# Tidying the declarations: widths of the shared staging tiles in SBUF and the list of semaphores for the output stage and for settling

A Trainium2 kernel in raw Bass, reviewed for correctness before it was run.

## The reference

~~~python
import math
import jax, jax.numpy as jnp
from jax import lax
import numpy as np
D_MODEL = 2048
BATCH = 1
SEQ = 1024
DEPTH = 1
CHUNK = 64
D_MIX = D_MODEL
EPS = 1e-6
A_WIDTH = D_MIX // 4
A_GROUPS = 4
A_GDIM = A_WIDTH // A_GROUPS
A_BLOCK = 128
B_HEAD_DIM = 64
B_HEADS = (D_MIX // 2) // B_HEAD_DIM
B_KV_HEADS = 4
B_GQA = B_HEADS // B_KV_HEADS
B_WIDTH = B_HEADS * B_HEAD_DIM
B_KV_WIDTH = B_KV_HEADS * B_HEAD_DIM
WINDOW = 128
WIN_CHUNKS = WINDOW // CHUNK
BAND = WIN_CHUNKS * CHUNK
C_WIDTH = D_MIX - A_WIDTH - B_WIDTH
POOL_SIZES = (2, 4, 8, 16)
C_GROUPS = 4
C_GDIM = C_WIDTH // C_GROUPS
REL_BUCKETS = 32
REL_MAX_DIST = 128
IN_SIZES = (A_WIDTH, A_WIDTH, A_WIDTH,
            B_WIDTH, B_KV_WIDTH, B_KV_WIDTH, B_WIDTH,
            C_WIDTH, C_WIDTH)
D_IN = A_WIDTH * 3 + B_WIDTH * 2 + B_KV_WIDTH * 2 + C_WIDTH * 2
kernel_name = "hybrid_gmlp_swa_pool_streaming_encoder"
def _split_points():
    pts, acc = [], 0
    for s in IN_SIZES[:-1]:
        acc += s
        pts.append(acc)
    return pts
def _rmsnorm(x, g):
    x32 = x.astype(jnp.float32)
    y = x32 * lax.rsqrt(jnp.mean(x32 * x32, axis=-1, keepdims=True) + EPS)
    return (y * g.astype(jnp.float32)).astype(x.dtype)
def _layernorm(x, g, b):
    x32 = x.astype(jnp.float32)
    mu = jnp.mean(x32, axis=-1, keepdims=True)
    var = jnp.mean(jnp.square(x32 - mu), axis=-1, keepdims=True)
    y = (x32 - mu) * lax.rsqrt(var + EPS)
    return (y * g.astype(jnp.float32) + b.astype(jnp.float32)).astype(x.dtype)
def _t5_buckets(rel):
    nb = REL_BUCKETS // 2
    ret = (rel > 0).astype(np.int32) * nb
    n = np.abs(rel)
    max_exact = nb // 2
    large = max_exact + (np.log(np.maximum(n, 1).astype(np.float32) / max_exact)
                         / np.float32(math.log(REL_MAX_DIST / max_exact))
                         * (nb - max_exact)).astype(np.int32)
    large = np.minimum(large, nb - 1)
    return (ret + np.where(n < max_exact, n, large)).astype(np.int32)
def _spatial_gating(u, v, ln_g, ln_b, w_s, b_s):
    B, S, _ = u.shape
    u = jax.nn.gelu(u, approximate=False)
    v = _layernorm(jax.nn.gelu(v, approximate=False), ln_g, ln_b)
    v = v.reshape(B, S // A_BLOCK, A_BLOCK, A_GROUPS, A_GDIM)
    pos = np.arange(A_BLOCK) // CHUNK
    mask = jnp.asarray(pos[None, :] <= pos[:, None], dtype=w_s.dtype)
    mixed = jnp.einsum('gij,bnjgd->bnigd', w_s * mask[None], v)
    mixed = mixed + jnp.transpose(b_s)[None, None, :, :, None]
    return u * mixed.reshape(B, S, A_WIDTH)
def _band(t, n_chunks):
    B, S, H, D = t.shape
    pad = (WIN_CHUNKS - 1) * CHUNK
    tp = jnp.pad(t, ((0, 0), (pad, 0), (0, 0), (0, 0)))
    tp = tp.reshape(B, n_chunks + WIN_CHUNKS - 1, CHUNK, H, D)
    return jnp.concatenate([tp[:, i:i + n_chunks] for i in range(WIN_CHUNKS)], axis=2)
def _swa_sink_attention(q, k, v, sinks, rel_bias):
    B, S, _ = q.shape
    nC = S // CHUNK
    qb = q.reshape(B, nC, CHUNK, B_KV_HEADS, B_GQA, B_HEAD_DIM)
    kb = _band(k.reshape(B, S, B_KV_HEADS, B_HEAD_DIM), nC)
    vb = _band(v.reshape(B, S, B_KV_HEADS, B_HEAD_DIM), nC)
    logits = jnp.einsum('bcqkgd,bcjkd->bckgqj', qb, kb).astype(jnp.float32)
    logits = logits * (1.0 / math.sqrt(B_HEAD_DIM))
    qi = np.arange(CHUNK)[:, None]
    kj = np.arange(BAND)[None, :]
    buckets = _t5_buckets(kj - (WIN_CHUNKS - 1) * CHUNK - qi)
    bias = jnp.transpose(rel_bias.astype(jnp.float32)[buckets], (2, 0, 1))
    logits = logits + bias.reshape(B_KV_HEADS, B_GQA, CHUNK, BAND)[None, None]
    key_chunk = jnp.arange(nC)[:, None] - (WIN_CHUNKS - 1) + (jnp.arange(BAND) // CHUNK)[None, :]
    valid = (key_chunk >= 0)[None, :, None, None, None, :]
    logits = jnp.where(valid, logits, jnp.float32(-1e30))
    sink = sinks.astype(jnp.float32).reshape(B_KV_HEADS, B_GQA)[None, None, :, :, None, None]
    m = jnp.maximum(jnp.max(logits, axis=-1, keepdims=True), sink)
    p = jnp.exp(logits - m)
    p = p / (jnp.sum(p, axis=-1, keepdims=True) + jnp.exp(sink - m))
    out = jnp.einsum('bckgqj,bcjkd->bcqkgd', p.astype(v.dtype), vb)
    return out.reshape(B, S, B_WIDTH)
def _multiscale_pool(xc, w_pool, scale):
    B, S, _ = xc.shape
    xg = xc.reshape(B, S, C_GROUPS, C_GDIM).astype(jnp.float32)
    cs = jnp.pad(lax.cumsum(xg, axis=1), ((0, 0), (1, 0), (0, 0), (0, 0)))
    t = jnp.arange(1, S + 1, dtype=jnp.float32)
    outs = []
    for g, w in enumerate(POOL_SIZES):
        c = cs[:, :, g]
        upper = c[:, 1:]
        lower = jnp.pad(c, ((0, 0), (w - 1, 0), (0, 0)))[:, :S]
        cnt = jnp.minimum(t, jnp.float32(w))[None, :, None]
        outs.append((upper - lower) / cnt - xg[:, :, g])
    pooled = jnp.stack(outs, axis=2).astype(xc.dtype)
    y = jnp.einsum('bsgd,gde->bsge', pooled, w_pool).reshape(B, S, C_WIDTH)
    return y * scale
def setup_inputs(seed: int = 0) -> dict:
    key = jax.random.key(seed)
    ks = jax.random.split(key, 13)
    f32 = jnp.float32
    n = lambda k, shape: jax.random.normal(k, shape, dtype=f32)
    return {
        "x": n(ks[0], (BATCH, SEQ, D_MODEL)),
        "norm_g": 1.0 + 0.1 * n(ks[1], (DEPTH, D_MODEL)),
        "w_in": n(ks[2], (DEPTH, D_MODEL, D_IN)) * D_MODEL ** -0.5,
        "a_ln_g": 1.0 + 0.1 * n(ks[3], (DEPTH, A_WIDTH)),
        "a_ln_b": 0.1 * n(ks[4], (DEPTH, A_WIDTH)),
        "a_w_s": n(ks[5], (DEPTH, A_GROUPS, A_BLOCK, A_BLOCK)) * A_BLOCK ** -0.5,
        "a_b_s": 1.0 + 0.1 * n(ks[6], (DEPTH, A_GROUPS, A_BLOCK)),
        "b_sinks": n(ks[7], (DEPTH, B_HEADS)),
        "rel_bias": 0.5 * n(ks[8], (REL_BUCKETS, B_HEADS)),
        "c_w_pool": n(ks[9], (DEPTH, C_GROUPS, C_GDIM, C_GDIM)) * C_GDIM ** -0.5,
        "c_scale": 1.0 + 0.1 * n(ks[10], (DEPTH, C_WIDTH)),
        "w_out": n(ks[11], (DEPTH, D_MIX, D_MODEL)) * D_MIX ** -0.5,
        "final_g": 1.0 + 0.1 * n(ks[12], (D_MODEL,)),
    }
def reference(x, norm_g, w_in, a_ln_g, a_ln_b, a_w_s, a_b_s, b_sinks, rel_bias,
              c_w_pool, c_scale, w_out, final_g):
    pts = _split_points()
    for l in range(DEPTH):
        h = _rmsnorm(x, norm_g[l])
        proj = jnp.einsum('bsd,de->bse', h, w_in[l])
        ua, va, ga, q, k, v, gb, xc, gc = jnp.split(proj, pts, axis=-1)
        ya = _spatial_gating(ua, va, a_ln_g[l], a_ln_b[l], a_w_s[l], a_b_s[l])
        yb = _swa_sink_attention(q, k, v, b_sinks[l], rel_bias)
        yc = _multiscale_pool(xc, c_w_pool[l], c_scale[l])
        mix = jnp.concatenate([ya * jax.nn.silu(ga),
                               yb * jax.nn.silu(gb),
                               yc * jax.nn.silu(gc)], axis=-1)
        x = x + jnp.einsum('bse,ed->bsd', mix, w_out[l])
    return _rmsnorm(x, final_g)
_drawn_inputs = setup_inputs
def setup_inputs(seed=0):
    import zlib
    import numpy as np
    out = dict(_drawn_inputs(seed))
    spreads = {}
    factors = {'a_ln_g': 3.791,
     'a_ln_b': 3.707,
     'a_b_s': 2.991,
     'b_sinks': 33.159,
     'rel_bias': 3.246,
     'c_scale': 2.752}
    for name, (base, spread) in spreads.items():
        noise = np.random.default_rng([zlib.crc32(name.encode()), seed]).standard_normal(out[name].shape)
        drawn = base * np.exp(spread * noise) if base else spread * noise
        out[name] = __import__('jax').numpy.asarray(drawn.astype(out[name].dtype))
    for name, factor in factors.items():
        out[name] = (out[name] * factor).astype(out[name].dtype)
    return out
~~~

## The kernel before

This version passed the check below.

Parts that the change does not touch are left out, as marked.

~~~python
import math
from contextlib import ExitStack
import numpy as np
import concourse.bass as bass
from concourse import mybir
ALU = mybir.AluOpType
ACT = mybir.ActivationFunctionType
AX = mybir.AxisListType
F32 = mybir.dt.float32
F32R = mybir.dt.float32r
P = 128
SEQ, D = 1024, 2048
HALVES = 2
HS = SEQ // HALVES
ST = HS // P
KT = D // P
CHUNK = 64
HEADS, KV_HEADS, DH = 16, 4, 64
EPS = 1e-6
REL_BUCKETS, REL_MAX_DIST = 32, 128
COLS = 256
REL = 192
WINDOW = 3 * CHUNK
POOLS = (2, 4, 8, 16)
SQUARES_LAG = 6
HIST = 16
G_K, G_V, G_VA, G_Q, G_UA, G_GA, G_C, G_OUT, GROUPS = 0, 2, 4, 8, 24, 28, 32, 40, 56
G_LAST = GROUPS - 4
TOTAL = 2 * GROUPS + 4
N_OUTPUTS = 6
G_LN = G_Q + 4
GW = 2048
PIECES = 16
SLOT_S, SLOT_PT, SLOT_PV = 9, 10, 11
GATES = 20
T_TILES = 34
M_A, M_C = 8, 12
def t_index(g):
    return g if g < G_V else g - G_Q + 2
def gate_index(g):
    if g < G_UA:
        return (g - G_Q) // 2
    if g < G_C:
        return 8 + g - G_UA
    return 16 + (g - G_C) // 2
def is_t(g):
    return g < G_V or G_Q <= g < G_OUT
def is_gate(g):
    return (G_Q <= g < G_UA and g % 2 == 1) or G_UA <= g < G_C or (G_C <= g < G_OUT and g % 2 == 1)
def split_parts(G):
    return 4 if G < 2 else 2
def split_index(G, part):
    return 2 * part + G if G < 2 else 2 * (G - 2) + 8 + part
def x_load(kt):
    return kt if kt < 4 else 4 + (kt - 4) // 2
def wait_loaded(eng, raw_loaded, first_loaded, G, part):
    if G < 2:
        eng.wait_ge(first_loaded[4 * G + part], 16)
    else:
        eng.wait_ge(raw_loaded[G % 2], 16 * (G // 2))
def wait_output(eng, bank_done, group_done, half, u, st):
    end = (G_VA, G_Q, G_OUT + 4, G_OUT + 8, G_OUT + 12, GROUPS)[u]
    if half == 1 and u == N_OUTPUTS - 1:
        last, end = (1, end) if st < 2 else (3, end + 4)
    else:
        last = ST - 1
    if st == last:
        eng.wait_ge(group_done, GROUPS * half + end)
    else:
        eng.wait_ge(bank_done[st], N_OUTPUTS * half + u + 1)
def tile_heads(i):
    return 8 * (i // 4) + i % 4, 8 * (i // 4) + 4 + i % 4
def build(nc, x, x_t, w, norm_g, ln_g, ln_b, w_s, b_s, sinks, rel_bias, one_hot, inv_count, w_pool,
          c_scale, final_g, out):
    table = nc.dram_tensor("rel_table", [CHUNK, HEADS, REL], F32).ap()
    with ExitStack() as ctx:
        def sb(name, shape, dt=F32):
            return ctx.enter_context(nc.sbuf_tensor(name, shape, dt))
        def psum(name):
            return ctx.enter_context(nc.psum_tensor(name, [P, 512], F32))
        def sem(name):
            return ctx.enter_context(nc.semaphore(name))
        op_hi = sb("op_hi", [P, KT, HS], F32R)
        op_lo = sb("op_lo", [P, KT, HS], F32R)
        mix = sb("mix", [P, KT, HS])
        raw = sb("raw", [P, 2, GW])
        w_hi = sb("w_hi", [P, 2, GW], F32R)
        w_lo = sb("w_lo", [P, 2, GW], F32R)
        x_raw = sb("x_raw", [P, 2, HS])
        x_sq = sb("x_sq", [P, 2, HS])
        rstd_row = sb("rstd_row", [P, HS])
        k_hi = sb("k_hi", [P, KV_HEADS, CHUNK + HS], F32R)
        k_lo = sb("k_lo", [P, KV_HEADS, CHUNK + HS], F32R)
        v = sb("v", [P, ST, KV_HEADS * DH])
        v_prev = sb("v_prev", [P, ST, KV_HEADS * DH])
        probs = sb("probs", [P, 528])
        probs_t = sb("probs_t", [P, 528])
        q_t = sb("q_t", [P, 528])
        q_stack = sb("q_stack", [P, 2, HS], F32R)
        aux = sb("aux", [P, 528])
        norm_g_sb = sb("norm_g_sb", [P, KT])
        ln_g_sb = sb("ln_g_sb", [P, 512])
        ln_b_sb = sb("ln_b_sb", [P, 512])
        w_s_sb = sb("w_s_sb", [P, 4, P])
        b_s_sb = sb("b_s_sb", [P, 4, P])
        sink_sb = sb("sink_sb", [P, HEADS])
        rel_sb = sb("rel_sb", [REL_BUCKETS, HEADS])
        one_hot_sb = sb("one_hot_sb", [REL_BUCKETS, REL])
        table_sb = sb("table_sb", [HEADS, REL])
        bias = sb("bias", [P, HEADS, P])
        inv_sb = sb("inv_sb", [P, 4, HIST])
        w_pool_sb = sb("w_pool_sb", [P, 4, P])
        c_scale_sb = sb("c_scale_sb", [P, 4])
        final_g_sb = sb("final_g_sb", [P, D])
        ones = sb("ones", [P, P])
        ident = sb("ident", [P, P])
        hist = sb("hist", [P, 4, HIST])
        head_sum = sb("head_sum", [P, HIST])
        eps_sb = sb("eps_sb", [P, 1])
        root_row = sb("root_row", [P, 4])
        rstd_col = sb("rstd_col", [P, 4])
        root_ln = sb("root_ln", [P, 4])
        rstd_ln = sb("rstd_ln", [P, 4])
        bn = sb("bn", [P, 4, 6])
        mean_var = sb("mean_var", [P, 4, 2])
        row_max = sb("row_max", [P, 4])
        sink_d = sb("sink_d", [P, 4])
        sink_e = sb("sink_e", [P, 4])
        row_sum = sb("row_sum", [P, 4])
        row_inv = sb("row_inv", [P, 4])
        ssq = sb("ssq", [P, ST, 4])
        ssq_sum = sb("ssq_sum", [P, ST])
        root_y = sb("root_y", [P, ST])
        rstd_y = sb("rstd_y", [P, ST])
        pre, act = x_raw[:, 0, :], x_sq[:, 0, :]
        k_stage = (q_t, pre)
        residual = [probs, probs_t, q_t, aux]
        T = [psum(f"t_bank{i}") for i in range(2)]
        N = [psum(f"n_bank{i}") for i in range(4)]
        E = [psum(f"e_bank{i}") for i in range(2)]
        S_bank, PT_bank, O_bank = (N[0], N[3]), N[1], N[2]
        act_warm = sem("act_warm")
        raw_loaded = [sem(f"raw_loaded{i}") for i in range(2)]
        first_loaded = [sem(f"first_loaded{i}") for i in range(8)]
        hi_done, lo_done, group_done = sem("hi_done"), sem("lo_done"), sem("group_done")
        norm_g_loaded = sem("norm_g_loaded")
        x_loaded = [sem(f"x_loaded{i}") for i in range(x_load(KT - 1) + 1)]
        x_raw_loaded = [sem(f"x_raw_loaded{i}") for i in range(2)]
        bank_done = [sem(f"bank_done{i}") for i in range(ST)]
        x_hi_done, x_lo_done, x_sq_done, x_acc_done = (sem("x_hi_done"), sem("x_lo_done"), sem("x_sq_done"),
                                                       sem("x_acc_done"))
        x_read = sem("x_read")
        m_hi_done, m_lo_done = sem("m_hi_done"), sem("m_lo_done")
        consts_loaded, consts_set = sem("consts_loaded"), sem("consts_set")
        table_copied, table_stored, bias_loaded = sem("table_copied"), sem("table_stored"), sem("bias_loaded")
        stats_done, root_done, rstd_done = sem("stats_done"), sem("root_done"), sem("rstd_done")
        t_evac, v_evac, v_saved, va_evac = sem("t_evac"), sem("v_evac"), sem("v_saved"), sem("va_evac")
        v_ready = sem("v_ready")
        ln_var, ln_root, ln_done = sem("ln_var"), sem("ln_root"), sem("ln_done")
        q_hi_done, q_lo_done, k_hi_done, k_lo_done = (sem("q_hi_done"), sem("q_lo_done"), sem("k_hi_done"),
                                                      sem("k_lo_done"))
        k_saved = sem("k_saved")
        s_ready, shifted, exp_done, p_ready = sem("s_ready"), sem("shifted"), sem("exp_done"), sem("p_ready")
        pt_ready, pt_evac, o_ready, o_evac = sem("pt_ready"), sem("pt_evac"), sem("o_ready"), sem("o_evac")
        gate_fn, gate_used = sem("gate_fn"), sem("gate_used")
        sgu_ready, pool_in, pool_ready = sem("sgu_ready"), sem("pool_in"), sem("pool_ready")
        res_loaded = [sem(f"res_loaded{i}") for i in range(ST)]
        y_evac, y_scaled, y_inverted, ssq_done, ssq_summed, y_root, y_normed, y_stored = (sem("y_evac"), sem("y_scaled"), sem("y_inverted"), sem("ssq_done"), sem("ssq_summed"), sem("y_root"),
                                                        sem("y_normed"), sem("y_stored"))
        dve_settled, act_settled, pool_settled = sem("dve_settled"), sem("act_settled"), sem("pool_settled")
        block = ctx.enter_context(nc.Block())
        @block.sync
        def _(sp):
            def store(half, st):
                s0 = HS * half + P * st
                if half == 0:
                    sp.wait_ge(y_normed, st + 1)
                else:
                    sp.wait_ge(y_normed, ST + 2 * st + 2)
                    sp.wait_ge(y_scaled, 2 * st + 2)
                sp.dma_start(out[s0:s0 + P, :], mix[:, 4 * st:4 * st + 4, :].rearrange("p c d -> p (c d)")
                             ).then_inc(y_stored, 16)
            def store_last():
                st = ST - 1
                for c, done, count in ((2, y_normed, ST + 2 * st + 1), (0, y_scaled, 2 * st + 1),
                                       (3, y_normed, ST + 2 * st + 2), (1, y_scaled, 2 * st + 2)):
                    sp.wait_ge(done, count)
                    sp.dma_start(out[SEQ - P:SEQ, 512 * c:512 * c + 512], mix[:, 4 * st + c, :]
                                 ).then_inc(y_stored, 16)
            def load_group(G):
                sp.wait_ge(lo_done, split_index(G - 2, split_parts(G - 2) - 1) + 1)
                g = G % GROUPS if G < 2 * GROUPS else G % GROUPS + G_LAST
                sp.dma_start(raw[:, G % 2, :], w[g]).then_inc(raw_loaded[G % 2], 16)
            def load_first(G, part):
                sp.dma_start(raw[:, G, 512 * part:512 * part + 512], w[G, :, 512 * part:512 * part + 512]
                             ).then_inc(first_loaded[4 * G + part], 16)
            def load_x(kt, n):
                sp.dma_start(mix[:, kt:kt + n, :].rearrange("p k s -> p (k s)"),
                             x_t[0, kt // 4, :, HS * (kt % 4):HS * (kt % 4 + n)]).then_inc(x_loaded[x_load(kt)], 16)
            def rows(a, n):
                return bass.AP(a.tensor, 0, [[0, P], [1, n]])
            def load_constants():
                for dst, src in ((rel_sb[:], rel_bias), (one_hot_sb[:], one_hot), (sink_sb[:], rows(sinks, HEADS)),
                                 (ln_g_sb[:], rows(ln_g, 512)), (ln_b_sb[:], rows(ln_b, 512)),
                                 (w_s_sb[:].rearrange("p g i -> p (g i)"), w_s),
                                 (b_s_sb[:].rearrange("p g i -> p (g i)"), rows(b_s, 512)),
                                 (inv_sb[:].rearrange("p g i -> p (g i)"), rows(inv_count, 4 * HIST)),
                                 (w_pool_sb[:].rearrange("p g i -> p (g i)"), w_pool), (c_scale_sb[:], c_scale),
                                 (final_g_sb[:], rows(final_g, D))):
                    sp.dma_start(dst, src).then_inc(consts_loaded, 16)
            load_first(0, 0)
            sp.dma_start(norm_g_sb[:], norm_g).then_inc(norm_g_loaded, 16)
            for part in range(4):
                if part > 0:
                    load_first(0, part)
                n = 1 if part == 0 else 2
                for kt in range(4 * part, 4 * part + 4, n):
                    load_x(kt, n)
                load_first(1, part)
            for half in range(HALVES):
                for g in range(GROUPS + 4 * half):
                    G = GROUPS * half + g
                    if G + 2 < TOTAL:
                        load_group(G + 2)
                    if half == 0 and g == 1:
                        load_constants()
                    if half == 0 and g == G_VA:
                        sp.wait_ge(table_copied, 1)
                        sp.dma_start(table.rearrange("q h r -> h q r"),
                                     table_sb[:].unsqueeze(1).broadcast_to([HEADS, CHUNK, REL])).then_inc(table_stored, 16)
                        sp.wait_ge(table_stored, 16)
                        for q0 in (0, CHUNK):
                            sp.dma_start(bias[q0:q0 + CHUNK, :, :],
                                         bass.AP(table.tensor, 127 - CHUNK, [[HEADS * REL - 1, CHUNK], [REL, HEADS], [1, P]])
                                         ).then_inc(bias_loaded, 16)
                    if G_OUT <= g < GROUPS and g % 4 == 1:
                        c = (g - G_OUT) // 4
                        n = 4 * half + c
                        if c == 0:
                            sp.wait_ge(m_lo_done, KT * (half + 1))
                        else:
                            sp.wait_ge(y_evac, ST * n)
                        for st in range(ST):
                            s0 = HS * half + P * st
                            sp.dma_start(residual[st][:, 0:512], x[s0:s0 + P, 512 * c:512 * c + 512]
                                         ).then_inc(res_loaded[st], 16)
                    if half == 0 and g >= G_LAST:
                        for kt in range(4 * (g - G_LAST), 4 * (g - G_LAST) + 4):
                            if kt >= 2:
                                sp.wait_ge(x_lo_done, KT + kt - 1)
                                sp.wait_ge(x_sq_done, KT + kt - 1)
                            sp.dma_start(x_raw[:, kt % 2, :], x_t[1, kt // 4, :, HS * (kt % 4):HS * (kt % 4) + HS]
                                         ).then_inc(x_raw_loaded[kt % 2], 16)
                    if half == 1 and 1 <= g <= ST:
                        store(0, g - 1)
            for st in range(ST - 1):
                store(1, st)
            store_last()
            sp.wait_ge(y_stored, 16 * (2 * ST - 1 + 4))
        @block.gpsimd
        def _(pool):
            settled = [0]
            def settle(ins):
                settled[0] += 1
                ins.then_inc(pool_settled, 1)
                pool.wait_ge(pool_settled, settled[0])
            pool.memset(ones[:], 1.0).then_inc(consts_set, 1)
            pool.memset(eps_sb[:], EPS).then_inc(consts_set, 1)
            settle(pool.memset(ident[:], 0.0))
            pool.affine_select(out=ident[:], in_=ident[:], compare_op=ALU.not_equal, fill=1.0, base=0,
                               pattern=[[-1, P]], channel_multiplier=1).then_inc(consts_set, 1)
            for half in range(HALVES):
                for kt in range(1, KT):
                    pool.wait_ge(x_sq_done, KT * half + kt + 1)
                    pool.tensor_tensor(rstd_row[:], rstd_row[:], x_sq[:, kt % 2, :], ALU.add
                                       ).then_inc(x_acc_done, 1)
                    pool.wait_ge(x_acc_done, (KT - 1) * half + kt)
        @block.scalar
        def _(sc):
            def square_y(half, c, sts=range(ST)):
                for st in sts:
                    n = ST * (4 * half + c) + st
                    sc.wait_ge(y_evac, n + 1)
                    if n >= 1:
                        sc.wait_ge(ssq_done, n)
                    sc.activation(E[1][:], mix[:, 4 * st + c, :], ACT.Square,
                                  accum_out=ssq[:, st, c:c + 1]).then_inc(ssq_done, 1)
            def root_of_y(half):
                sc.wait_ge(ssq_summed, half + 1)
                sc.activation(root_y[:], ssq_sum[:], ACT.Sqrt, bias=eps_sb[:], scale=1.0 / D
                              ).then_inc(y_root, 1)
            def finish(st):
                col = slice(st, st + 1)
                sc.wait_ge(ssq_summed, 2 + st)
                sc.activation(root_y[:, col], ssq_sum[:, col], ACT.Sqrt, bias=eps_sb[:], scale=1.0 / D
                              ).then_inc(y_root, 1)
                sc.wait_ge(y_inverted, 2 + st)
                for c in range(2):
                    tile = mix[:, 4 * st + c, :]
                    sc.activation(tile, tile, ACT.Copy, scale=rstd_y[:, col]).then_inc(y_scaled, 1)
            def split_hi(G, parts=(0, 1)):
                for part in parts:
                    wait_loaded(sc, raw_loaded, first_loaded, G, part)
                    if G >= 2:
                        sc.wait_ge(group_done, G - 1)
                    width = GW // split_parts(G)
                    part = slice(width * part, width * part + width)
                    sc.activation(w_hi[:, G % 2, part], raw[:, G % 2, part], ACT.Copy).then_inc(hi_done, 1)
            def x_tile(half, kt):
                return mix[:, kt, :] if half == 0 else x_raw[:, kt % 2, :]
            def x_hi(half, kt):
                if half == 0:
                    sc.wait_ge(x_loaded[x_load(kt)], 16)
                else:
                    sc.wait_ge(x_raw_loaded[kt % 2], 16 * (kt // 2 + 1))
                    sc.wait_ge(group_done, G_LAST + kt // 4 + 1)
                sc.activation(op_hi[:, kt, :], x_tile(half, kt), ACT.Copy, scale=norm_g_sb[:, kt:kt + 1]
                              ).then_inc(x_hi_done, 1)
            def x_square(half, kt):
                src = x_tile(half, kt)
                if kt == 0:
                    if half == 1:
                        sc.wait_ge(t_evac, T_TILES)
                    sc.activation(rstd_row[:], src, ACT.Square).then_inc(x_sq_done, 1)
                else:
                    if kt >= 3:
                        sc.wait_ge(x_acc_done, (KT - 1) * half + kt - 2)
                    sc.activation(x_sq[:, kt % 2, :], src, ACT.Square).then_inc(x_sq_done, 1)
            def k_tile_hi(half, pair):
                if half == 1:
                    sc.wait_ge(k_saved, 2)
                sc.wait_ge(t_evac, T_TILES * half + pair + 1)
                for a in range(2):
                    for to in (a, 1 - a):
                        sc.activation(k_hi[64 * to:64 * to + 64, 2 * pair + a, CHUNK:CHUNK + HS],
                                      k_stage[pair][64 * a:64 * a + 64, 0:HS], ACT.Copy).then_inc(k_hi_done, 1)
            def q_tile_hi(half, i):
                n = 8 * half + i
                sc.wait_ge(t_evac, T_TILES * half + t_index(G_Q + 2 * i) + 1)
                if n >= 1:
                    sc.wait_ge(s_ready, 2 * n)
                for a in range(2):
                    rows = slice(64 * a, 64 * a + 64)
                    sc.activation(q_stack[rows, a, :], q_t[rows, 0:HS], ACT.Copy).then_inc(q_hi_done, 1)
            def mix_hi(half, kt):
                if kt < 12:
                    sc.wait_ge(x_read, 3 * half + kt // 4 + 1)
                else:
                    sc.wait_ge(group_done, GROUPS * half + G_OUT)
                sc.wait_ge(gate_used, GATES * (half + 1) - (1 if kt < KT - 1 else 0))
                sc.activation(op_hi[:, kt, :], mix[:, kt, :], ACT.Copy).then_inc(m_hi_done, 1)
            sc.wait_ge(consts_set, 1)
            sc.activation(root_ln[:], ones[:, 0:4], ACT.Copy).then_inc(act_warm, 1)
            for part in range(4):
                split_hi(0, (part,))
                if part == 0:
                    sc.wait_ge(norm_g_loaded, 16)
                for kt in range(4 * part, 4 * part + 4):
                    x_hi(0, kt)
                    if kt >= SQUARES_LAG:
                        x_square(0, kt - SQUARES_LAG)
                split_hi(1, (part,))
            sc.wait_ge(consts_set, 3)
            for half in range(HALVES):
                for g in range(GROUPS + 4 * half):
                    G = GROUPS * half + g
                    if g == G_VA:
                        sc.wait_ge(v_saved, half + 1)
                        for st in range(ST):
                            wait_output(sc, bank_done, group_done, half, 0, st)
                            sc.activation(v[:, st, :], N[st][:, 0:256], ACT.Copy, scale=rstd_col[:, st:st + 1]
                                          ).then_inc(v_evac, 1)
                    if g == G_Q:
                        if half == 1:
                            sc.wait_ge(y_stored, 16 * ST)
                        for st in range(ST):
                            wait_output(sc, bank_done, group_done, half, 1, st)
# ... lines 378 to 416 left out
                    if 0 <= n < PIECES:
                        m = PIECES * half + n
                        sc.wait_ge(pt_ready, m + 1)
                        if m >= 1:
                            sc.wait_ge(o_ready, m)
                        sc.activation(probs_t[:, 0:512], PT_bank[:], ACT.Copy).then_inc(pt_evac, 1)
                    n = g - 1 - SLOT_S
                    if 0 <= n < PIECES:
                        m = PIECES * half + n
                        sc.wait_ge(shifted, 2 * m + 2)
                        sc.activation(sink_e[:], sink_d[:], ACT.Exp).then_inc(exp_done, 1)
                        sc.activation(probs[:, 0:512], probs[:, 0:512], ACT.Exp).then_inc(exp_done, 1)
                    if g == G_OUT - 1:
                        for kt in range(KT - 1):
# ... lines 431 to 450 left out
        def _(ve):
            settled = [0]
            def settle(ins):
                settled[0] += 1
                ins.then_inc(dve_settled, 1)
                ve.wait_ge(dve_settled, settled[0])
            def split_lo(G, parts=(0, 1)):
                for part in parts:
# ... lines 459 to 478 left out
            def softmax_scores(half, n):
# ... lines 480 to 483 left out
                for c in range(2):
                    rows = slice(64 * c, 64 * c + 64)
                    for a in range(2):
                        last = ve.scalar_tensor_tensor(
                            out=probs[rows, 256 * a:256 * a + 256].rearrange("p (t s) -> p t s", t=2),
                            in0=S_bank[a][rows, 0:2 * WINDOW].rearrange("p (t s) -> p t s", t=2)[:, :, 64 * c:64 * c + P],
                            scalar=DH ** -0.5, in1=bias[rows, 2 * i + a, :].unsqueeze(1).broadcast_to([64, 2, P]),
                            op0=ALU.mult, op1=ALU.add)
                settle(last)
                if half == 0 and tp == 0:
                    off = probs[0:64, 0:512].rearrange("p (h t s) -> p h t s", h=2, t=2)[:, :, 0, 0:64]
                    settle(ve.memset(off, -1e30))
                scores = probs[:, 0:512].rearrange("p (b s) -> p b s", b=4)
                sink4 = sink_sb[:, 2 * i:2 * i + 2].unsqueeze(2).broadcast_to([P, 2, 2])
                settle(ve.tensor_reduce(row_max[:], scores, AX.X, ALU.max))
# ... lines 499 to 514 left out
            def q_tile_lo(half, i):
                for a in range(2):
                    ve.wait_ge(q_hi_done, 16 * half + 2 * i + a + 1)
                    own, other = slice(64 * a, 64 * a + 64), slice(64 - 64 * a, 128 - 64 * a)
                    ve.tensor_tensor(q_stack[other, a, :], q_t[own, 0:HS], q_stack[own, a, :].bitcast(F32),
                                     ALU.subtract).then_inc(q_lo_done, 1)
            def softmax_norm(half, n):
                m = PIECES * half + n
                ve.wait_ge(exp_done, 2 * m + 2)
                scores = probs[:, 0:512].rearrange("p (b s) -> p b s", b=4)
                settle(ve.tensor_reduce(row_sum[:], scores, AX.X, ALU.add))
                settle(ve.tensor_tensor(row_sum[:], row_sum[:], sink_e[:], ALU.add))
# ... lines 527 to 536 left out
            def pool_means(half, j):
                window = POOLS[j]
                bufs, src = (probs_t, q_t), probs
                for m in range(j + 1):
                    lo, by, dst = 2 ** (m + 1) - 1, 2 ** m, bufs[m % 2]
                    settle(ve.tensor_tensor(dst[:, lo:HIST + HS], src[:, lo:HIST + HS],
                                            src[:, lo - by:HIST + HS - by], ALU.add))
                    src = dst
                last = ve.scalar_tensor_tensor(out=aux[:, HIST:HIST + HS], in0=src[:, HIST:HIST + HS],
                                               scalar=1.0 / window, in1=probs[:, HIST:HIST + HS],
                                               op0=ALU.mult, op1=ALU.subtract)
                if half == 0:
                    settle(last)
                    settle(ve.tensor_tensor(head_sum[:], src[:, HIST:2 * HIST], inv_sb[:, j, :], ALU.mult))
                    last = ve.tensor_tensor(aux[:, HIST:2 * HIST], head_sum[:], probs[:, HIST:2 * HIST],
                                            ALU.subtract)
                last.then_inc(pool_in, 1)
            def take_y(half, c, sts=range(ST)):
                for st in sts:
                    wait_output(ve, bank_done, group_done, half, 2 + c, st)
                    ve.wait_ge(res_loaded[st], 16 * (4 * half + c + 1))
                    ve.tensor_tensor(mix[:, 4 * st + c, :], N[st][:], residual[st][:, 0:512], ALU.add
                                     ).then_inc(y_evac, 1)
            def sum_ssq():
                ve.wait_ge(ssq_done, 16)
                ve.tensor_reduce(ssq_sum[:], ssq[:], AX.X, ALU.add).then_inc(ssq_summed, 1)
            def norm_y(st):
                if st == 0:
                    ve.wait_ge(y_root, 1)
                    ve.reciprocal(rstd_y[:], root_y[:]).then_inc(y_inverted, 1)
                    ve.wait_ge(y_inverted, 1)
                row = mix[:, 4 * st:4 * st + 4, :].rearrange("p c d -> p (c d)")
                ve.scalar_tensor_tensor(out=row, in0=row, scalar=rstd_y[:, st:st + 1], in1=final_g_sb[:],
                                        op0=ALU.mult, op1=ALU.mult).then_inc(y_normed, 1)
            def weigh_y(c):
                ve.wait_ge(ssq_done, 16 + 4 * c + 4)
                for st in range(ST):
                    tile = mix[:, 4 * st + c, :]
                    settle(ve.tensor_tensor(tile, tile, final_g_sb[:, 512 * c:512 * c + 512], ALU.mult))
            def finish_sum(st):
                ve.wait_ge(ssq_done, 29 + st)
                ve.tensor_reduce(ssq_sum[:, st:st + 1], ssq[:, st, :], AX.X, ALU.add).then_inc(ssq_summed, 1)
            def finish(st):
                ve.wait_ge(y_root, 2 + st)
                ve.reciprocal(rstd_y[:, st:st + 1], root_y[:, st:st + 1]).then_inc(y_inverted, 1)
                ve.wait_ge(y_inverted, 2 + st)
                tile = mix[:, 4 * st + 2, :]
                ve.tensor_scalar(tile, tile, rstd_y[:, st:st + 1], None, ALU.mult).then_inc(y_normed, 1)
                tile = mix[:, 4 * st + 3, :]
                ve.scalar_tensor_tensor(out=tile, in0=tile, scalar=rstd_y[:, st:st + 1],
                                        in1=final_g_sb[:, 1536:2048], op0=ALU.mult, op1=ALU.mult
                                        ).then_inc(y_normed, 1)
            ve.memset(k_hi[:, :, 0:CHUNK].bitcast(F32), 0.0)
            ve.memset(k_lo[:, :, 0:CHUNK].bitcast(F32), 0.0)
# ... lines 591 to 599 left out
            for half in range(HALVES):
                for g in range(GROUPS + 4 * half):
                    G = GROUPS * half + g
# ... lines 603 to 660 left out
                    if g > G_Q and is_t(g - 1):
                        h = g - 1
                        ve.wait_ge(group_done, G)
                        if h < G_UA and h % 2 == 0:
                            take(half, h, q_t[:, 0:HS])
                        elif G_C <= h and h % 2 == 0:
                            j = (h - G_C) // 2
                            settle(ve.tensor_copy(probs[:, 0:HIST], hist[:, j, :]))
                            take(half, h, probs[:, HIST:HIST + HS])
                            settle(ve.tensor_copy(hist[:, j, :], probs[:, HS:HS + HIST]))
                            if j == 0:
                                ve.wait_ge(o_ready, PIECES * (half + 1))
# ... lines 673 to 692 left out
                    if h >= 0 and is_gate(h):
                        gate_ready(half, h)
                        if h < G_UA:
                            if half == 1 and h == G_Q + 1:
                                ve.wait_ge(y_stored, 16 * ST)
                            ve.scalar_tensor_tensor(out=mix[:, (h - G_Q) // 2, :], in0=act[:, 0:HS],
                                                    scalar=1.0, in1=pre[:, 0:HS], op0=ALU.add, op1=ALU.mult
                                                    ).then_inc(gate_used, 1)
                            ve.wait_ge(gate_used, GATES * half + gate_index(h) + 1)
                        elif h < G_GA:
                            j = h - G_UA
                            ve.wait_ge(sgu_ready, 4 * half + j + 1)
                            settle(ve.tensor_tensor(
                                aux[:, 0:HS].rearrange("p (b i) -> p b i", b=4),
                                E[0][:].rearrange("p (b i) -> p b i", b=4),
                                b_s_sb[:, j, :].unsqueeze(1).broadcast_to([P, 4, P]), ALU.add))
                            ve.tensor_tensor(mix[:, M_A + j, :], aux[:, 0:HS], act[:, 0:HS], ALU.mult
                                             ).then_inc(gate_used, 1)
                            ve.wait_ge(gate_used, GATES * half + gate_index(h) + 1)
# ... lines 712 to 737 left out
        def _(pe):
# ... lines 739 to 746 left out
            def t_products(half, g, part):
                G = GROUPS * half + g
# ... lines 749 to 775 left out
            def n_group(half, g, width, kts, sts=range(ST)):
                G = GROUPS * half + g
# ... lines 778 to 807 left out
            def n_free(half, g, st):
                if g == G_V and half == 1:
                    pe.wait_ge(y_evac, ST * 3 + st + 1)
                if g == G_VA:
                    pe.wait_ge(v_evac, ST * half + st + 1)
                if g == G_OUT:
                    pe.wait_ge(o_evac, PIECES * (half + 1))
                if g > G_OUT:
                    c = min((g - G_OUT) // 4, 3)
                    pe.wait_ge(y_evac, ST * (4 * half + c - 1) + st + 1)
            def scores(half, n):
                i, tp, m = n // 2, n % 2, PIECES * half + n
# ... lines 820 to 833 left out
            def transpose(half, n):
# ... lines 835 to 838 left out
                for b in range(4):
                    mm = pe.transpose(PT_bank[:, P * b:P * b + P], probs[:, P * b:P * b + P], ident[:])
                mm.then_inc(pt_ready, 1)
            def values(half, n):
# ... lines 843 to 848 left out
                for tl in range(2):
                    st = 2 * tp + tl
                    for a in range(2):
                        kv = 2 * (i // 4) + a
                        d, at = slice(64 * kv, 64 * kv + 64), (2 * a + tl) * P
                        for c, vals in enumerate((v_prev, v)):
                            mm = pe.matmul(O_bank[64 * a:64 * a + 64, P * tl + 64 * c:P * tl + 64 * c + 64],
                                           vals[:, st, d], probs_t[:, at + 64 * c:at + 64 * c + 64],
                                           start=True, stop=True)
                mm.then_inc(o_ready, 1)
            for half in range(HALVES):
                for g in range(GROUPS + 4 * half):
# ... lines 861 to 905 left out
                    if G_C <= g < G_OUT and g % 2 == 1:
                        j = (g - G_C) // 2
                        pe.wait_ge(pool_in, 4 * half + j + 1)
                        if j >= 1:
                            pe.wait_ge(gate_used, GATES * half + 16 + j)
                        pe.matmul(E[1][:], w_pool_sb[:, j, :], aux[:, HIST:HIST + HS], start=True, stop=True
                                  ).then_inc(pool_ready, 1)
def t5_bucket(rel):
# ... lines 914 to 941 left out
def kernel(x, norm_g, w_in, a_ln_g, a_ln_b, a_w_s, a_b_s, b_sinks, rel_bias, c_w_pool, c_scale, w_out, final_g):
# ... lines 943 to 948 left out
    one_hot = (t5_bucket(np.arange(REL) - 127)[None, :] == np.arange(REL_BUCKETS)[:, None]).astype(np.float32)
    counts = np.array([[1.0 / min(t + 1, window) for t in range(HIST)] for window in POOLS], np.float32)
    arrays = {
        "x": x[0],
# ... lines 953 to 960 left out
        "one_hot": one_hot,
        "inv_count": counts.reshape(1, 4 * HIST),
        "w_pool": c_w_pool[0].transpose(1, 0, 2).reshape(P, 4 * P),
        "c_scale": c_scale[0].reshape(4, P).T,
# ... lines 965 to 968 left out
    args = [nc.dram_tensor(k, a.shape, mybir.dt.from_np(a.dtype), kind="ExternalInput").ap()
            for k, a in arrays.items()]
    out = nc.dram_tensor("out_dram", (SEQ, D), F32, kind="ExternalOutput").ap()
# ... lines 972 to 975 left out
~~~

## The change

The four staging tiles `probs`, `probs_t`, `q_t` and `aux` take their width from the constants that define it, `HIST + HS`, in place of a literal. The overlong tuple that declares the semaphores of the output stage is split into three short lines, grouped by purpose. A semaphore for settling the scalar engine is dropped, since only the vector and gpsimd engines use a settle helper. The instruction streams are meant to stay as they were.

~~~diff
--- before.py
+++ after.py
@@ -92,13 +92,13 @@
         k_hi = sb("k_hi", [P, KV_HEADS, CHUNK + HS], F32R)
         k_lo = sb("k_lo", [P, KV_HEADS, CHUNK + HS], F32R)
         v = sb("v", [P, ST, KV_HEADS * DH])
         v_prev = sb("v_prev", [P, ST, KV_HEADS * DH])
-        probs = sb("probs", [P, 528])
-        probs_t = sb("probs_t", [P, 528])
-        q_t = sb("q_t", [P, 528])
+        probs = sb("probs", [P, HIST + HS])
+        probs_t = sb("probs_t", [P, HIST + HS])
+        q_t = sb("q_t", [P, HIST + HS])
         q_stack = sb("q_stack", [P, 2, HS], F32R)
-        aux = sb("aux", [P, 528])
+        aux = sb("aux", [P, HIST + HS])
         norm_g_sb = sb("norm_g_sb", [P, KT])
         ln_g_sb = sb("ln_g_sb", [P, 512])
         ln_b_sb = sb("ln_b_sb", [P, 512])
         w_s_sb = sb("w_s_sb", [P, 4, P])
@@ -164,11 +164,12 @@
         pt_ready, pt_evac, o_ready, o_evac = sem("pt_ready"), sem("pt_evac"), sem("o_ready"), sem("o_evac")
         gate_fn, gate_used = sem("gate_fn"), sem("gate_used")
         sgu_ready, pool_in, pool_ready = sem("sgu_ready"), sem("pool_in"), sem("pool_ready")
         res_loaded = [sem(f"res_loaded{i}") for i in range(ST)]
-        y_evac, y_scaled, y_inverted, ssq_done, ssq_summed, y_root, y_normed, y_stored = (sem("y_evac"), sem("y_scaled"), sem("y_inverted"), sem("ssq_done"), sem("ssq_summed"), sem("y_root"),
-                                                        sem("y_normed"), sem("y_stored"))
-        dve_settled, act_settled, pool_settled = sem("dve_settled"), sem("act_settled"), sem("pool_settled")
+        ssq_done, ssq_summed = sem("ssq_done"), sem("ssq_summed")
+        y_evac, y_root, y_inverted = sem("y_evac"), sem("y_root"), sem("y_inverted")
+        y_scaled, y_normed, y_stored = sem("y_scaled"), sem("y_normed"), sem("y_stored")
+        dve_settled, pool_settled = sem("dve_settled"), sem("pool_settled")
         block = ctx.enter_context(nc.Block())
         @block.sync
         def _(sp):
             def store(half, st):
~~~

## The check

The check is the build for the chip, then a run in the instruction-level simulator with its race detector on. The run must end, and the outputs must be finite and agree with the reference within bounds. The ways it can end:

A. it passes
B. a data race: two accesses to the same memory (SBUF, PSUM or DRAM) that nothing orders, a PSUM bank conflict among them
C. a semaphore race: a wait that different increments can meet, or an increment or clear that is not ordered with a wait and can change what the wait sees
D. deadlock or hang: instructions wait on each other for ever, whether the build finds the cycle, the simulator stops, or the run times out
E. NaN or inf turns up in an output or on the way
F. wrong values: finite, but they differ from the reference by more than the check allows
G. a read of memory that was never written or still holds another tile's data, or an access out of bounds
H. the build refuses the kernel: no space, an operand or instruction that the hardware rules do not allow, or a check of the builder such as low-precision accumulation
I. the chip stops the program with an error

## The review, before the run

The change touches declarations only. The kernel before it passed, so the questions are whether any size, name binding or allocation changed, and whether a deleted name is still used.

**Deleted name.** `act_settled` is gone. A remaining use would raise a NameError while the kernel is built. This is the place that deserves the least trust, because parts of the scalar block are not shown (lines 378 to 416 and 431 to 450).
- Both users of a settle semaphore define a helper at the head of their block: `settled = [0]` and `def settle(ins)`, with `pool_settled` in gpsimd and `dve_settled` in vector.
- The scalar block opens directly with `def square_y` and has no counter or helper. All its function definitions down to `mix_hi` are visible, and none names `act_settled`.
- Its visible instructions signal through dedicated semaphores: `ssq_done`, `y_root`, `y_scaled`, `hi_done`, `x_hi_done`, `k_hi_done`, `exp_done`, `pt_evac`.
- The hidden scalar lines sit inside the group loop or after it. A direct use there would need its own running count, and no such counter is set up before the loop.

**Tile widths.** `SEQ // HALVES` gives HS = 512, and HIST = 16, so `HIST + HS` is 528, the old literal. Both constants are module-level and defined before `build`. Each tile stays at 2112 bytes per partition and the order of SBUF allocation is unchanged, so every address and the total stay the same.

The visible accesses still fit:
- `dst[:, lo:HIST + HS]` ends at 528.
- `hist` is saved from `probs[:, HS:HS + HIST]`, columns 512 to 527.
- `aux[:, HIST:HIST + HS]` ends at 528.
- `residual[st][:, 0:512]` and `probs[:, 0:512]` are shorter.

`k_stage` and `residual` still alias the same tiles, so the ordering needed for their reuse is unchanged.

**Semaphore bindings.** The old tuple bound eight names in order: `y_evac`, `y_scaled`, `y_inverted`, `ssq_done`, `ssq_summed`, `y_root`, `y_normed`, `y_stored`. The new three lines bind 2 + 3 + 3 = 8 names. Each variable receives the semaphore with its own string, with no swap, duplicate or omission. Because the tuples are unpacked on one line each, position matters, and each position matches.

**Allocation of semaphores.** Reordering can only change which hardware index a name gets. Nothing shown uses an index or relies on two semaphores being adjacent. The visible declarations come to about 87 before and 86 after, far below the 256 per core. All are opened in the same `ExitStack` before `nc.Block()`, so no index is recycled during the kernel.

**Counts against waits, renamed area.**
- `y_stored`: four stores in half 0, three in half 1, then four pieces from `store_last`. That is 11 × 16 = 176, and the final wait is `16 * (2 * ST - 1 + 4)` = 176.
- `y_normed`: four increments from half 0, then two per tile in `finish`. The waits are `st + 1` for half 0, then `ST + 2 * st + 1` and `ST + 2 * st + 2`.
- `y_scaled`: two per tile, waited for as `2 * st + 1` and `2 * st + 2`.
- `y_inverted`: one from `norm_y(0)`, then one per tile, waited for as `2 + st`.
- `pool_settled`: one increment, one wait for 1.

None of these lines changed, so their ordering is that of the version that passed.

**PSUM, numerics, initial contents.** There are still 2 + 4 + 2 = 8 banks. No matmul flag, dtype, memset or DMA changed. Race detection sees the same accesses ordered by the same increments and waits.

Chances: A 96%, B 0.5%, C 0.5%, D 0.5%, E 0.2%, F 0.5%, G 0.3%, H 1.3%, I 0.2%.

Forecast: A.

## The result

The version passed the check.

## Which parts matter

Each of these was run through the same check:

- the change without its part at lines 96 to 100 (from `probs = sb("probs", [P, 528])`) of the kernel before: passed the check
- the change without its part at lines 168 to 170 (from `y_evac, y_scaled, y_inverted, ssq_done, ssq_summed, y_root, y_normed, `) of the kernel before: passed the check

## Why

The change rewrites declarations and leaves every printed instruction alone. Three things could still have moved: tile sizes, name bindings and the resources handed out.

**Tile widths.** `HS = SEQ // HALVES` is 512 and `HIST = 16`, so `HIST + HS` is 528, the literal it replaces. Both are module constants defined before `build`. The tightest printed accesses need exactly that width: `dst[:, lo:HIST + HS]`, `aux[:, HIST:HIST + HS]` and `probs[:, HS:HS + HIST]` all end at column 528.
- A slip to `HS` alone would have left 512 columns, and those slices would name columns past the end of the tile (not run).
- A slip upwards had little room. Summed by shape, the declared tiles take 227,220 bytes per partition, padding aside, against 224 KiB (229,376). `2 * HS` would add 4 × 1984 = 7,936 bytes and pass that limit (not run).

**Semaphore names.** The old tuple bound eight names. The three new lines bind 2 + 3 + 3 = 8, each to a separate `sem(...)` call. A lost name, for instance `y_inverted`, would raise a NameError at its first use while the kernel is built (not run). A consistent one-to-one exchange of the label strings would not alter any count, because waits and increments go through the Python variable.

**The deleted `act_settled`.** The printed scalar block has no settle helper and never names it. The helpers shown are gpsimd's, with `pool_settled`, and vector's, with `dve_settled`. Some scalar lines are left out, so the text alone does not prove the name unused. The passing run does, for every line that the build executed: a use there would have stopped the build.

**Counts and ordering.** These rest on unchanged lines. `y_stored` gets 4 + 3 + 4 = 11 increments of 16, and the last wait is `16 * (2 * ST - 1 + 4)` = 176. The aliases `residual = [probs, probs_t, q_t, aux]` and `k_stage = (q_t, pre)` still name the same tiles. Their reuse is still guarded by waits such as `sp.wait_ge(m_lo_done, KT * (half + 1))`. Declared semaphores go from 87 to 86.

**What the partial runs decide.** Leaving out either part also passed. So the widths part does not need the semaphore part, nor the reverse, and neither hides in the other a fault that this check finds.

**What is not settled.** No addresses, semaphore numbers or instruction listings are shown. That the programs are identical apart from semaphore numbering is inferred from the source. Nothing printed compares their speed.

## On a chip

No chip run is shown. By the code the tile addresses, operands and synchronisation pattern should not differ from the version before, so the change itself adds no known chip risk. The declared tiles exceed the roughly 208 KiB that the Trainium skill's page "SBUF — State Buffer" gives as usable beside the DMA-descriptor scratch; the printed DMAs are all issued from sync, which by the DMA page uses no descriptor ring in SBUF, and the build accepted the space, but nothing shown tests this on hardware.

## The review in hindsight

The forecast was right. The deciding steps were to evaluate `HIST + HS` as 528 against the old literal and to count the eight semaphore names on each side of the diff. The review also chose the right place to distrust, the deleted `act_settled`.

One inference there was stronger than its support: "A direct use there would need its own running count." A single use with a literal wait value would need no counter, so the absence of a helper made a use unlikely without excluding it. The run closed that point.

The review took the SBUF total as unchanged and did not add it up. That was enough for this change. The sum would have shown how little room a wrong width expression had.

## What to carry to other kernels

When a change touches only declarations, evaluate each new size expression with the real constants and compare it with the old literal and with the furthest column any access reaches. For a regrouped list of semaphores, count the names and check that each variable still gets its own call. For a deleted name, search every engine's block; where lines cannot be read, a completed build is the evidence that no executed line uses it.
